# A change to a kernel

A Trainium2 kernel in raw Bass. Each change is traced through the code before it is run; then its result is given, and at the end why.

## The inputs

From the reference program:

~~~python
D_MODEL = 1024
BATCH = 1
SEQ = 512
DEPTH = 2
GRID_W = 64
CTX_LEN = 256
D_MIX = D_MODEL
D_FOURIER = D_MIX // 2
FOURIER_GROUPS = 8
FOURIER_GW = D_FOURIER // FOURIER_GROUPS
D_MLSTM = D_MIX - D_FOURIER
MLSTM_HEADS = 4
MLSTM_HD = D_MLSTM // MLSTM_HEADS
N_GATE = 4 * MLSTM_HEADS
D_IN = D_FOURIER + 2 * D_MLSTM + N_GATE
CONV_K = 3
CHUNK = 128
D_FF = 2816
N_MOD = 9
FFN_RES = 0.5
EPS = 1e-6
kernel_name = "hybrid_fourier_mlstm_macaron_dit"
_drawn_inputs = setup_inputs
def setup_inputs(seed: int = 0) -> dict:
    key = jax.random.key(seed)
    ks = jax.random.split(key, 20)
    nrm = lambda k, shape, s: jax.random.normal(k, shape, jnp.float32) * s
    forget_bias = jnp.linspace(3.0, 6.0, MLSTM_HEADS, dtype=jnp.float32)
    gb = nrm(ks[14], (DEPTH, 4, MLSTM_HEADS), 0.1)
    gb = gb + jnp.stack([jnp.zeros_like(forget_bias), forget_bias,
                         jnp.zeros_like(forget_bias), forget_bias])[None]
    return {
        "x": nrm(ks[0], (BATCH, SEQ, D_MODEL), 1.0),
        "c": nrm(ks[1], (BATCH, D_MODEL), 1.0),
        "ctx": nrm(ks[2], (BATCH, CTX_LEN, D_MODEL), 1.0),
        "c_ctx": nrm(ks[3], (D_MODEL,), 1.0),
        "w_ada": nrm(ks[4], (DEPTH, D_MODEL, N_MOD * D_MODEL), 0.5 * D_MODEL ** -0.5),
        "b_ada": nrm(ks[5], (DEPTH, N_MOD * D_MODEL), 0.02),
        "norm_w": 1.0 + nrm(ks[6], (DEPTH, 6, D_MODEL), 0.05),
        "w_ff_in": nrm(ks[7], (DEPTH, 2, D_MODEL, 2 * D_FF), D_MODEL ** -0.5),
        "w_ff_out": nrm(ks[8], (DEPTH, 2, D_FF, D_MODEL), D_FF ** -0.5),
        "w_in": nrm(ks[9], (DEPTH, D_MODEL, D_IN), D_MODEL ** -0.5),
        "w_fmix": nrm(ks[10], (DEPTH, FOURIER_GROUPS, FOURIER_GW, FOURIER_GW), FOURIER_GW ** -0.5),
        "conv_w": nrm(ks[11], (DEPTH, CONV_K, CONV_K, D_MLSTM), (CONV_K * CONV_K) ** -0.5),
        "conv_b": nrm(ks[12], (DEPTH, D_MLSTM), 0.02),
        "w_qkv": nrm(ks[13], (DEPTH, 3, MLSTM_HEADS, MLSTM_HD, MLSTM_HD), MLSTM_HD ** -0.5),
        "gate_b": gb,
        "mlstm_norm_w": 1.0 + nrm(ks[15], (DEPTH, D_MLSTM), 0.05),
        "w_out": nrm(ks[16], (DEPTH, D_MIX, D_MODEL), D_MIX ** -0.5),
    }
def setup_inputs(seed=0):
    import zlib
    import numpy as np
    out = dict(_drawn_inputs(seed))
    spreads = {}
    factors = {'conv_b': 3.072, 'mlstm_norm_w': 4.469}
    for name, (base, spread) in spreads.items():
        noise = np.random.default_rng([zlib.crc32(name.encode()), seed]).standard_normal(out[name].shape)
        drawn = base * np.exp(spread * noise) if base else spread * noise
        out[name] = __import__('jax').numpy.asarray(drawn.astype(out[name].dtype))
    for name, factor in factors.items():
        out[name] = (out[name] * factor).astype(out[name].dtype)
    return out
~~~

## The kernel

This version passes the check below. Parts that the changes do not touch are left out, as marked.

~~~python
from contextlib import ExitStack, contextmanager
import numpy as np
import concourse.bass as bass
from concourse import mybir
F32 = mybir.dt.float32
F32R = mybir.dt.float32r
BF16 = mybir.dt.bfloat16
ALU = mybir.AluOpType
ACT = mybir.ActivationFunctionType
AX_X = mybir.AxisListType.X
P = 128
D = 1024
KC = D // P
# ... lines 14 to 21 left out
GT = GW // P
SLOT = 2048
HB = 512
EPS = 1e-6
NEG = -1e30
# ... lines 27 to 36 left out
A_TRI = A_FW + 4 * P
# ... lines 38 to 121 left out
def build(nc, x_in, w_ada0, w_ada_t, c_row_in, w_ff_in, w_ff_out, w_in, w_gates, w_out, w_qkv, cvec_in, gate_b_in,
          b_col_in, nw_col_in, nw_out_in, convw_in, convb_in, hn_w_in, fmix_in, dft_l_in, dft_c_in, dft_g_in, tri_in, x_out, gate_out_rows, nm_store, out):
    ctx = ExitStack()
    with ctx:
# ... lines 126 to 135 left out
        arena = sb("arena", [P, XN + 2 * HG])
# ... lines 137 to 149 left out
        silu_row = sb("silu_row", [P, 2, D])
        ada_col = sb("ada_col", [P, 4, 2])
        gate_row = sb("gate_row", [P, 2, D])
        ident = sb("ident", [P, P])
        mask = sb("mask", [P, 2, P], BF16)
        ident_bf = sb("ident_bf", [P, P], BF16)
# ... lines 156 to 259 left out
        tri = at(A_TRI, 2 * P).rearrange("p (d t) -> p d t", d=2)
        xab = at(A_XAB, NT * P).rearrange("p (t n) -> p t n", t=NT)
        place = {"gate": A_GATE, "head": A_HEAD}
        def small(n, which="gate", end=A_DFTG):
# ... lines 264 to 302 left out
        S = {}
        for name in (
            "c_in silu_one row_spread x_late mod_made mod_act early_consts consts pool_consts ada0_used dve_consts "
            "c_late shift_mm shift_read shift_sb shift_cols scale_one xT_sb first_mod first_act first_hi first_lo "
            "w_raw0 w_raw1 w_hi w_lo w_used "
            "ada_raw ada_used c_row silu_row fin_read gate_cols row_mm gate_sb gate_st silu_c "
# ... lines 309 to 375 left out
        def mixer_act(act, sub, split_w, first_out, late_split, load_constants):
# ... lines 377 to 393 left out
            def split(s):
                split_w(n0 + s, (n0 + s) % 2, KC * 16 if s == 2 else SLOT)
# ... lines 396 to 452 left out
                    if a < 2:
                        to = dst[:, g * GW:g * GW + w]
                    else:
                        to = dst[:, g * GT:(g + 1) * GT, 0:HD]
                        src = src.rearrange("p (t n) -> p t n", n=P)
                    ins = nc.scalar.activation(to, src, ACT.Copy, scale=float(HD) ** -0.5 if a in (1, 2) else 1.0)
                ins.then_inc(S["qkv_sb"], 1)
            def weights(h, d):
                md = 2 * (4 * m + h) + d
                act.wait_ge(S["mb_mm"], md + 1)
                if h:
                    act.wait_ge(S["io_mm"], md - 1)
                for t in outs[0] + outs[1]:
                    col = scan_col(d, scan_k(d, t), h)
                    ins = nc.scalar.activation(wt[:, d, t, :], ps[:, max_bank[d] + t // GT, (t % GT) * P:(t % GT + 1) * P], ACT.Exp,
                                               bias=r_tok[:, col:col + 1])
                ins.then_inc(S["wt_sb"], 1)
            def deviation(h):
                act.wait_ge(S["hvar"], 4 * m + h + 1)
                nc.scalar.activation(den[:, 0, 0, 0:n_out], mv[:, 0:n_out, 1], ACT.Sqrt, bias=eps[:, 0:1]).then_inc(S["hstd"], 1)
            for h in range(HEADS):
                k = 4 * m + h
                project(h, 0)
                act.wait_ge(S["ab_mm"], k + 1)
                take(ab, ps[:, 6, 0:256], 1.0, "ab_sb")
                project(h, 1)
                act.wait_ge(S["xab_mm"], k + 1)
                ins = nc.scalar.activation(xab[:, 0:NTL, :].rearrange("p t n -> p (t n)"), ps[:, 6, :], ACT.Copy)
                if ctx_out:
                    ins = nc.scalar.activation(xab[:, NTL:NT, :].rearrange("p t n -> p (t n)"), ps[:, 7, 0:CTX], ACT.Copy)
                ins.then_inc(S["xab_sb"], 1)
                if h:
# ... lines 485 to 491 stand in the diff
                w0 = sub["groups"][0] * P
                turns = ps[:, 7, :].rearrange("p (a u) -> p u a", a=2)
                for g, u0, u1 in ((0, 0, w0 // 2), (1, w0 // 2, SEQ // 2)):
                    ins = nc.scalar.activation(mixT[:, g, h, 0:2 * (u1 - u0)].rearrange("p (u a) -> p u a", a=2), turns[:, u0:u1, :], ACT.Copy)
                if ctx_out:
                    ins = nc.scalar.activation(mixT[:, 1, h, P:GW], ps[:, 6, 0:CTX], ACT.Copy)
                ins.then_inc(S["f_sb"], 1)
                if h == HEADS - 1:
                    first_out(sub)
                weights(h, 1)
            deviation(HEADS - 1)
        def mixer_dve(dve, own, sub, split_w, first_out):
            m, n0, l = sub["mix"], sub["slot"], sub["l"]
            outs = head_tiles(sub)
            n_out = sum(sub["groups"])
            link = own.link
            g5 = g16.rearrange("p (t d b h) -> p t d b h", t=NT, d=2, b=2)
            v8 = lambda a: a.rearrange("p (d c) -> p d c", d=2)
            def split(s):
                split_w(n0 + s, (n0 + s) % 2, KC * 16 if s == 2 else SLOT)
            def conv(h):
                dve.wait_ge(S["win_evac"], 12 * m + h + 1)
                src = xmT[:, h, 0:SEQ].rearrange("p (r c) -> p r c", c=64)
                dst = convT[:, h, 0:SEQ].rearrange("p (r c) -> p r c", c=64)
                csrc, cdst = xmT[:, h, SEQ:TOK], convT[:, h, SEQ:TOK]
                w = convw[:, l, h, :]
                link(nc.vector.tensor_scalar(convT[:, h, :], xmT[:, h, :], w[:, 4:5], convb[:, l, h:h + 1], ALU.mult, ALU.add))
                def tap(o, s, k):
                    return nc.vector.scalar_tensor_tensor(out=o, in0=s, scalar=w[:, k:k + 1], in1=o, op0=ALU.mult, op1=ALU.add)
                R, C = SEQ // 64, 64
                for dy in (-1, 0, 1):
                    for dx in (-1, 0, 1):
# ... lines 524 to 533 left out
            def gates_abs():
                dve.wait_ge(S["g_tok"], m + 1)
                gv = g16.rearrange("p (a b h) -> p a b h", b=2, h=4)
                link(nc.vector.tensor_tensor(g16.rearrange("p (t j) -> p t j", t=NT), ps[:, 7, 0:96].rearrange("p (t j) -> p t j", t=NT),
                                             gate_b[:, l, :].unsqueeze(1).to_broadcast([P, NT, 16]), ALU.add))
                nc.vector.scalar_tensor_tensor(out=g_abs, in0=gv[:, :, 1, :], scalar=-1.0, in1=gv[:, :, 1, :], op0=ALU.mult,
# ... lines 540 to 555 left out
            def gates_max():
# ... lines 557 to 559 left out
                nc.vector.tensor_tensor_scan(cm_row[0:32], r_row[0:32], r_row[0:32], NEG, ALU.max, ALU.max)
                back = r_row[32:64, P - 1::-1]
                link(nc.vector.tensor_tensor_scan(cm_row[32:64, P - 1::-1], back, back, NEG, ALU.max, ALU.max))
            def gates_m():
# ... lines 564 to 566 left out
                for d in range(2):
                    for h in range(HEADS):
                        sl = slice(d * 32 + h, d * 32 + h + 21, 4)
                        ins = nc.vector.tensor_tensor_scan(m0[:, sl], rmax0[:, sl], btot0[:, sl], 0.0, ALU.max, ALU.add)
# ... lines 571 to 574 left out
            def gates_rows():
# ... lines 576 to 579 left out
                nc.vector.tensor_scalar(d_row[0:64], m_row[0:64], -1.0, cols[0:64, 0:1], ALU.mult, ALU.add)
                nc.vector.tensor_scalar(nm_split[0], m_row[0:64], -1.0, None, ALU.mult).then_inc(S["nm_hi"], 1)
                nc.vector.tensor_scalar(rw_row[0:64], r_row[0:64], cols[0:64, 1:2], None, ALU.subtract).then_inc(S["g_rows"], 1)
            def maxima_low():
                dve.wait_ge(S["nm_hi"], m + 1)
                nc.vector.scalar_tensor_tensor(out=nm_split[1], in0=m_row[0:64], scalar=-1.0, in1=nm_split[0].bitcast(F32),
                                               op0=ALU.mult, op1=ALU.subtract).then_inc(S["nm_lo"], 1)
            def gates_arg():
                dve.wait_ge(S["g_T"], m + 1)
                nc.vector.scalar_tensor_tensor(out=em_arg, in0=ps[:, 7, 0:64], scalar=-1.0, in1=b_tok, op0=ALU.mult,
# ... lines 590 to 609 left out
            def values(h, d):
                if d == 0:
                    dve.wait_ge(S["qkv_sb"], 4 * (4 * m + h) + 4)
                nc.vector.tensor_tensor(wv[:, d], vtok, wst[:, d, :, h].unsqueeze(2).to_broadcast([P, NT, HV]), ALU.mult).then_inc(S["wv_sb"], 1)
            def states(h, d):
# ... lines 615 to 618 left out
                for k in range(NT - 1):
                    col = scan_col(d, k, h)
                    ins = nc.vector.scalar_tensor_tensor(out=cst[:, d, k + 1, :], in0=cst[:, d, k, :], scalar=dec[:, col:col + 1],
                                                         in1=ps[:, 4 + k // 3, (k % 3) * HV:(k % 3 + 1) * HV],
                                                         op0=ALU.mult, op1=ALU.add)
# ... lines 624 to 626 left out
            def scores(h, d):
# ... lines 628 to 630 left out
                for g in range(2):
                    nt = len(outs[g])
                    wg = wt[:, d, g * GT:g * GT + nt, :].rearrange("p t n -> p (t n)")
                    ins = nc.vector.tensor_tensor(wg, wg, ps[:, g, 0:nt * P], ALU.mult)
                ins.then_inc(S["p_sb"], 1)
            def gather(h, d):
# ... lines 637 to 639 left out
                for g, nt, ng in parts:
                    ins = nc.vector.tensor_tensor(ng, ps[:, inter_bank[d] + g, 0:nt * HV].rearrange("p (t n) -> p t n", n=HV),
                                                  wi[:, d, g * GT:g * GT + nt, h].unsqueeze(2).to_broadcast([P, nt, HV]), ALU.mult)
# ... lines 643 to 648 left out
                for g, nt, ng in parts:
                    ins = nc.vector.tensor_tensor(ng, ng, ps[:, intra_bank[d] + g, 0:nt * HV].rearrange("p (t n) -> p t n", n=HV), ALU.add)
# ... lines 651 to 653 left out
            def combine(h):
# ... lines 655 to 657 left out
                link(nc.vector.scalar_tensor_tensor(out=den[:, 1, :, 0:n_out], in0=dn, scalar=-1.0, in1=dn, op0=ALU.mult, op1=ALU.max))
# ... lines 659 to 661 left out
                hs, back = hsum(h)[:, 0:n_out, :], num[:, 1, 0:n_out, 0:HD]
                own.mark(nc.vector.tensor_tensor(hs, num[:, 0, 0:n_out, 0:HD], rd[0], ALU.mult))
                link(nc.vector.tensor_tensor(back, back, rd[1], ALU.mult))
                link(nc.vector.tensor_tensor(hs, hs, back, ALU.add))
                for t in range(n_out):
                    ins = nc.vector.bn_stats(bn[:, t, :], hsum(h)[:, t, :])
                link(ins)
                for t in range(n_out):
                    ins = nc.vector.bn_aggr(mv[:, t, :], bn[:, t, :])
                ins.then_inc(S["hvar"], 1)
            def normed(h):
                dve.wait_ge(S["hstd"], 4 * m + h + 1)
                link(nc.vector.reciprocal(den[:, 0, 1, 0:n_out], den[:, 0, 0, 0:n_out]))
                for t in range(n_out):
                    ins = nc.vector.tensor_scalar(hsum(h)[:, t, :], hsum(h)[:, t, :], mv[:, t, 0:1], den[:, 0, 1, t:t + 1], ALU.subtract, ALU.mult)
                ins.then_inc(S["hn"], 1)
            def mixed(h):
                dve.wait_ge(S["hnT"], 4 * m + h + 1)
                for g in range(2):
                    w = sub["groups"][g] * P
                    mg = mixT[:, g, 4 + h, 0:w]
                    ins = nc.vector.scalar_tensor_tensor(out=mg, in0=ps[:, 6 + g, 0:w], scalar=hn_w[:, l, h:h + 1], in1=mg,
                                                         op0=ALU.mult, op1=ALU.mult)
                ins.then_inc(S["mix_done"], 1)
            dve.wait_ge(S["w_used"], 2 * (n0 + 7) + START)
            link(nc.vector.memset(vtok[:, :, HD:HV], 1.0))
            link(nc.vector.memset(cst[:, :, 0, :], 0.0))
            nc.vector.tensor_tensor(nm_pick, ident[0:16, 0:8], ident[0:16, 8:16], ALU.add).then_inc(S["nm_sel"], 1)
            dve.wait_ge(S["g_w"], m + 1)
            for h in range(HEADS):
                if h:
                    normed(h - 1)
                values(h, 0)
# ... lines 695 to 701 stand in the diff
                if h == HEADS - 1:
                    first_out(sub)
                states(h, 1)
                scores(h, 1)
                gather(h, 0)
                gather(h, 1)
                combine(h)
            normed(HEADS - 1)
            mixed(HEADS - 1)
        def head_out(pe, sub, h):
            mh = 4 * sub["mix"] + h
            n_out = sum(sub["groups"])
            gt = sub["groups"][0]
            pe.wait_ge(S["hn"], mh + 1)
            for t in range(n_out):
                ins = nc.tensor.transpose(ps[:, 6 + t // gt, (t % gt) * P:(t % gt + 1) * P], hsum(h)[:, t, :], ident[:])
            ins.then_inc(S["hnT"], 1)
        def mixer_pe(pe, sub, turn_late, banks_free):
            mm = nc.tensor.matmul
            m, n0 = sub["mix"], sub["slot"]
            outs = head_tiles(sub)
            n_out = sum(sub["groups"])
            ctx_out = n_out == NT
            def chunk(ch, groups):
                n = n0 + ch // 2 + (1 if ch >= 4 else 0)
                pe.wait_ge(S["w_lo"], n + 1 + START)
                if ch >= 4:
                    pe.wait_ge(S["win_evac"], 12 * m + ch - 2)
                hi = w_hi[n % 2][:].rearrange("p (k n) -> p k n", k=KC)
                lo = w_lo[n % 2][:].rearrange("p (k n) -> p k n", k=KC)
                c = ch % 2
                for k in range(KC):
                    for i, (w, xx) in enumerate(((hi, xn_hi), (hi, xn_lo), (lo, xn_hi))):
# ... lines 735 to 762 left out
            for t in range(NT):
                ins = nc.tensor.transpose(ps[:, 7, t * 16:t * 16 + 16], acc[0:16, t // GT, (t % GT) * P:(t % GT + 1) * P], ident[0:16, 0:16])
# ... lines 765 to 768 left out
            for d in range(2):
                mm(ps[:, 7, 96 + 32 * d:128 + 32 * d], tri[:, d, :], lfs[:, d].rearrange("p k h -> p (k h)"), start=True, stop=True)
# ... lines 771 to 773 left out
            nc.tensor.transpose(ps[0:64, 7, 224:352], r_tok, ident[:]).then_inc(S["g_rT"], 1)
            chunk(7, out_groups)
            pe.wait_ge(S["g_rmx"], m + 1)
            mm(ps[0:1, 7, 352:416], cols[0:64, 2:3], ident[0:64, 0:64], start=True, stop=True).then_inc(S["g_rr"], 1)
# ... lines 778 to 784 left out
            for i, row in enumerate((m_row, d_row, rw_row)):
                ins = nc.tensor.transpose(ps[:, 7, 64 * i:64 * i + 64], row[0:64], ident[0:64, 0:64])
# ... lines 787 to 805 left out
            def maxima(h, d):
# ... lines 807 to 814 left out
                for g in range(2):
                    nt = len(outs[g])
                    mm(ps[:, b0 + g, 0:nt * P], ident_bf[:], mask[:, d, :].unsqueeze(1).to_broadcast([P, nt, P]), start=True, stop=False)
# ... lines 818 to 915 left out
        def _(sp):
# ... lines 917 to 966 left out
            sp.dma_start(silu_row[:, 1, :], c_row_in[:, 1, :].to_broadcast([P, D])).then_inc(S["c_late"], 16)
# ... lines 968 to 970 left out
            for dst, src in ((nw_out[:], nw_out_in), (convw[:], convw_in), (convb[:], convb_in), (hn_w[:], hn_w_in), (tri, tri_in), (gate_b[:], gate_b_in)):
                sp.dma_start(dst, src).then_inc(S["consts"], 16)
# ... lines 973 to 1025 left out
        def _(pool):
            nc.gpsimd.memset(ones[:, 0:1], 1.0)
            nc.gpsimd.memset(eps, EPS)
            nc.gpsimd.memset(ident[:], 0.0).then_inc(S["pool_consts"], 1)
            pool.wait_ge(S["pool_consts"], 1)
            nc.gpsimd.affine_select(out=ident[:], in_=ident[:], compare_op=ALU.not_equal, fill=1.0, base=0,
                                    pattern=[[-1, P]], channel_multiplier=1).then_inc(S["pool_consts"], 1)
            steps = Count(pool, S["fold"])
            def fold(sub, h):
# ... lines 1035 to 1048 left out
                nc.gpsimd.tensor_tensor(t_[0], up, down2, ALU.add)
                nc.gpsimd.tensor_tensor(t_[1], down, up2, ALU.add)
                nc.gpsimd.tensor_tensor(t_[2], up, down2, ALU.subtract)
                nc.gpsimd.tensor_tensor(t_[3], down, up2, ALU.subtract)
                for i in range(2):
                    ins = nc.gpsimd.tensor_tensor(spare[i], at_tok(i * q, 1), at_tok(n + i * q, 1), ALU.add)
# ... lines 1055 to 1058 left out
                for i0, a, b, op in ((0, 0, 1, ALU.add), (n, 0, 1, ALU.subtract), (q, 2, 3, ALU.subtract), (n + q, 2, 3, ALU.add)):
# ... lines 1060 to 1064 left out
                if sum(sub["groups"]) == NT:
# ... lines 1066 to 1068 left out
                    steps.mark(nc.gpsimd.tensor_tensor(c2, cx[:, 1:P], cx[:, CTX - 1:P:-1], ALU.add))
# ... lines 1070 to 1077 left out
            def rebuild(sub):
                pool.wait_ge(S["xn_done"], sub["xn"])
                for kh in range(2):
                    hi, lo = x_block(sub, kh, 0)
                    nc.gpsimd.tensor_tensor(t_raw(sub, kh), hi.bitcast(F32), lo.bitcast(F32), ALU.add).then_inc(S["t_x"], 1)
            def sums(sub, q, par, first=False, second=False):
# ... lines 1084 to 1091 left out
                adds.link(nc.gpsimd.tensor_tensor(s21[:, 1, :], a21, a22, ALU.add))
# ... lines 1093 to 1116 left out
        def _(act):
            loop = plain_loop(act)
            def split_w(n, par, width=SLOT):
                if isinstance(n, int) and n >= N_SLOTS:
                    return
                act.wait_ge(S[f"w_raw{par}"], n * 8 + (16 - 8 * par))
                if not isinstance(n, int) or n >= 2:
                    act.wait_ge(S["w_used"], n * 2 - 2 + START)
                nc.scalar.activation(w_hi[par][:, 0:width], raw[par][:, 0:width], ACT.Copy).then_inc(S["w_hi"], 1)
# ... lines 1126 to 1136 left out
            def stage(sub, g, s):
# ... lines 1138 to 1146 left out
                if b is not None:
                    prenorm_scale(x0 + b, tiles[b], b)
# ... lines 1149 to 1158 left out
            def prenorm_scale(xi, t, i):
                act.wait_ge(S["rs2"], xi + 1)
                nc.scalar.activation(ys(i), x[:, t, :], ACT.Copy, scale=stat[:, i, 5:6]).then_inc(S["xs"], 1)
# ... lines 1162 to 1182 left out
            def late_scale(prev, sub, i):
                prenorm_scale(sub["xn"] - GT + i, tiles_of(prev)[1][i], i)
            def late_split(prev, sub, i):
                prenorm_split(sub["xn"] - GT + i, tiles_of(prev)[1][i], turn_bank((sub["l"], sub["j"]), i))
            def to_mixer(prev, sub):
# ... lines 1188 to 1194 left out
                split_w(n0 + 1, (n0 + 1) % 2)
# ... lines 1196 to 1199 left out
            def load_constants(sub):
                l, j = sub["l"], sub["j"]
                if sub["kind"] == "mix":
                    act.wait_ge(S["xn_done"], sub["xn"])
                    act.dma_start(qkv_w, w_qkv[l].rearrange("a h d e -> d a h e")).then_inc(S["mix_const"], 16)
                    for dst, src in ((fmix_w, fmix_in[l]), (dft_g, dft_g_in), (tri, tri_in)):
# ... lines 1206 to 1225 left out
            act.dma_start(silu_row[0:1, 0], c_row_in[:, 0]).then_inc(S["c_row"], 16)
# ... lines 1227 to 1229 left out
            nc.scalar.activation(silu_row[0:1, 0], silu_row[0:1, 0], ACT.Silu).then_inc(S["silu_one"], 1)
# ... lines 1231 to 1239 left out
            nc.scalar.activation(silu_row[:, 0, :], psum_tile(1), ACT.Copy).then_inc(S["silu_row"], 1)
            act.wait_ge(S["pool_consts"], 2)
            first_stat(0)
            first_stat(1)
            prenorm_scale(0, 0, 0)
            first_stat(2)
            prenorm_scale(1, 1, 1)
            prenorm_scale(2, 2, 2)
            turned_copy(0)
            split_w(0, 0)
# ... lines 1250 to 1252 left out
            for k in range(KC):
# ... lines 1254 to 1258 left out
                if k == 1:
                    split_w(1, 1)
                if k == 2:
                    act.wait_ge(S["c_late"], 16)
                    nc.scalar.activation(silu_row[:, 1, :], silu_row[:, 1, :], ACT.Silu).then_inc(S["silu_row"], 1)
            def gate_silu(sub, k, n, f, s, groups):
                act.wait_ge(S["w_used"], n * 2 + 2 + START)
                for part in in_parts(sub, groups):
                    b, col, _, wd = part
                    ins = nc.scalar.activation(gate_out(sub, f, part), ps[:, s * 4 + b, col:col + wd], ACT.Silu)
                ins.then_inc(S["silu"], 1)
            def lead(prev, sub):
# ... lines 1271 to 1277 left out
                def scale_(i):
                    if prev and i < late:
                        prenorm_scale(x0 + i, tiles[i], i)
                def split_(i):
                    if i < late:
                        prenorm_split(x0 + i, tiles[i], turn_bank((sub["l"], sub["j"]), i))
                if prev:
                    evacuate(prev, 1)
                split_w(n0 + 1, 1 - par0)
                stat_(0)
                stat_(1)
                scale_(0)
                scale_(1)
                gate_silu(sub, 0, n0, 0, 0, (0,))
                stat_(2)
                scale_(2)
                split_w(n0 + 2, par0)
                split_(0)
                split_(1)
                gate_silu(sub, 1, n0 + 1, 1, 1, (0,))
                split_w(n0 + 3, 1 - par0)
                split_(2)
                gate_silu(sub, 2, n0 + 2, 2, 0, (0,))
                split_w(n0 + 4, par0)
                gate_silu(sub, 3, n0 + 3, 3, 1, (0,))
            def late_turned(sub, i):
                act.wait_ge(S["xT"], GT + i + 1)
                act.wait_ge(S["mod_made"], 1 if i == 0 else 2)
                b = turn_bank((0, 0), i)
                for k in range(KC):
                    part = ps[:, b + k // 4, (k % 4) * P:(k % 4 + 1) * P]
                    s = 0 if i == 0 else 1
                    ins = nc.scalar.activation(part, part, ACT.Identity, scale=m_scale[:, k, s:s + 1], bias=m_shift[:, k, s:s + 1])
                ins.then_inc(S["mod_act"], 1)
                act.wait_ge(S["mod_act"], 1 if i == 0 else 2)
                act.sem_inc(S["modded"], 1)
            def first_lead(sub):
# ... lines 1315 to 1325 stand in the diff
                split_w(3, 1)
                late_turned(sub, 0)
                prenorm_split(*tile(0))
                prenorm_split(*tile(1))
                gate_silu(sub, 2, 2, 2, 0, (0,))
                split_w(4, 0)
                late_turned(sub, 2)
                prenorm_split(*tile(2))
                gate_silu(sub, 3, 3, 3, 1, (0,))
            def t_hi(sub, i, a):
                act.wait_ge(S["t_f"], 6 * sub["st"] + a)
                nc.scalar.activation(t_block(sub, i)[0], t_raw(sub, {1: 0, 3: 2, 2: 3, 4: 1}[i]), ACT.Copy).then_inc(S["t_hi"], 1)
            def pair_hi(sub, i, r, first=False):
                par0 = sub["slot"] % 2
                ins = nc.scalar.activation(pair_out(par0, i, 0), pair_raw(par0, i, raw[r], first), ACT.Copy)
                ins.then_inc(S["w_hi" if i == 3 else "q_hi"], 1)
            def copy_out(sub, i, bank_):
                nc.scalar.activation(fast_tmp(sub, i), ps[:, bank_, 0:sub["wide"]], ACT.Copy).then_inc(S["snap"], 1)
            def fast_in(sub):
                n0, st = sub["slot"], ST * sub["st"]
                par0, n1 = n0 % 2, n0 + 2 * LEAD
                for k, n, f, s in tail_steps(sub):
                    if k < 2 * LEAD - 1:
                        split_w(n + 1, (par0 + s + 1) % 2)
                    else:
                        act.wait_ge(S[f"w_raw{par0}"], n1 * 8 + (16 - 8 * par0))
                        act.wait_ge(S["w_used"], 2 * (n1 - 1) + START)
                        pair_hi(sub, 0, par0)
                        act.wait_ge(S["s_sum"], 2 * st + 1)
                        pair_hi(sub, 1, par0, first=True)
                    gate_silu(sub, k, n, f, s, (1,))
                    if k == LEAD + 1:
                        t_hi(sub, 2, 5)
# ... lines 1359 to 1368 left out
                for q, s in fast_steps(sub, loop, 0):
# ... lines 1370 to 1387 left out
                    else:
                        split_w(n + 1, par0)
# ... lines 1390 to 1403 left out
            for sub in SUBS:
# ... lines 1405 to 1415 left out
                else:
                    to_mixer(prev, sub)
                    mixer_act(act, sub, split_w, first_out, lambda i: late_split(prev, sub, i), load_constants)
                for g in range(len(sub["groups"])):
# ... lines 1420 to 1430 left out
                    for s, n, par, what, st in out_steps(sub, g, loop, 0):
                        more = not (isinstance(s, int) and s == sub["k_slots"] - 1)
                        ahead = (pb + par + 1) % 2
                        if sub["kind"] == "mix" and g and 0 < s < sub["groups"][0]:
                            prenorm_scale(sub["xn"] + s, s, s)
                        if more:
                            hj(sub, g, s * 2 + 2, n * 2 + 2, 2 * ahead)
                        if sub["kind"] == "ffn" or g or s:
                            split_w(n + 1, ahead)
                        if more:
                            hj(sub, g, s * 2 + 3, n * 2 + 3, 2 * ahead + 1)
                        if sub["kind"] == "mix" and g and s == 0:
                            prenorm_scale(sub["xn"], 0, 0)
# ... lines 1444 to 1459 left out
        def _(dve):
# ... lines 1461 to 1463 left out
            def split_w(n, par, width=SLOT):
                if isinstance(n, int) and n >= N_SLOTS:
                    return
                dve.wait_ge(S["w_hi"], n + 1)
                if not isinstance(n, int) or n >= 2:
                    dve.wait_ge(S["w_used"], n * 2 - 2 + START)
                nc.vector.tensor_tensor(w_lo[par][:, 0:width], raw[par][:, 0:width], w_hi[par][:, 0:width].bitcast(F32),
                                        ALU.subtract).then_inc(S["w_lo"], 1)
# ... lines 1472 to 1477 left out
            def unit(count, half, u):
# ... lines 1479 to 1482 left out
                for s in range(n_streams):
                    dve.wait_ge(S["ada_used"], count * 2 + (s + START))
                    ins = nc.vector.scalar_tensor_tensor(out=junk[:], in0=acc[:].rearrange("p a n -> p (a n)"), scalar=1.0,
                                                         in1=silu_row[:, s, :], op0=ALU.mult, op1=ALU.mult,
# ... lines 1487 to 1490 left out
            def add_bias(h, hl, src):
                bias = b_col[:, bass.ds(h * 4, 4)].unsqueeze(2).to_broadcast([P, 4, 2])
                dst = vecs[:, bass.ds(hl, 1), :, :].rearrange("p a c s -> p (a c) s")
                nc.vector.tensor_tensor(dst, src, bias, ALU.add).then_inc(S["fin_read"], 1)
# ... lines 1495 to 1497 left out
            def gate_cols(sub):
# ... lines 1499 to 1502 left out
                nc.vector.scalar_tensor_tensor(out=half, in0=half, scalar=0.5 if sub["kind"] == "ffn" else 1.0, in1=nw, op0=ALU.mult,
                                               op1=ALU.mult).then_inc(S["gate_cols"], 1)
            def make_mod(l, j):
# ... lines 1506 to 1508 left out
                own.link(nc.vector.scalar_tensor_tensor(
                    out=m_scale[:], in0=vecs[:, h + 2:h + 4].rearrange("p a c s -> p (a c) s"), scalar=1.0,
                    in1=nw_col[:, l, j, :].unsqueeze(2).to_broadcast([P, KC, 2]), op0=ALU.add, op1=ALU.mult))
# ... lines 1512 to 1514 left out
            def prenorm_mod(xi, t, b):
# ... lines 1516 to 1518 left out
                own.link(nc.vector.tensor_tensor(tile, tile, m_scale[:, :, s].unsqueeze(2).to_broadcast([P, KC, P]), ALU.mult))
                nc.vector.tensor_tensor(tile, tile, m_shift[:, :, s].unsqueeze(2).to_broadcast([P, KC, P]),
                                        ALU.add).then_inc(S["modded"], 1)
# ... lines 1522 to 1526 left out
            def residual(sub, g, i):
                dve.wait_ge(S["y_sq"], sub["y"] + g * sub["groups"][0] + i + 1)
                t = tiles_of(sub)[g][i]
                nc.vector.tensor_tensor(ys(i), psum_tile(i), gate_row[:, 0 if t < NTL else 1, :], ALU.mult).then_inc(S["gated"], 1)
# ... lines 1531 to 1533 left out
                nc.vector.scalar_tensor_tensor(out=x[:, t, :], in0=ys(i), scalar=stat[:, i, 2:3], in1=x[:, t, :],
                                               op0=ALU.mult, op1=ALU.add).then_inc(S["x_new"], 1)
# ... lines 1536 to 1552 left out
            def to_mixer(prev, sub):
# ... lines 1554 to 1560 left out
                split_w(n0 + 1, (n0 + 1) % 2)
# ... lines 1562 to 1580 left out
            def scale_part(k, s):
                dve.wait_ge(S["scale_raw"][k], 16)
                if parts:
                    dve.wait_ge(S["ada0_used"], len(parts))
                parts.append((k, s))
                nc.vector.scalar_tensor_tensor(out=junk[:], in0=scale_unit(k), scalar=1.0, in1=silu_row[:, s, :], op0=ALU.mult,
                                               op1=ALU.mult, accum_out=scale_sum[:, k, s:s + 1]).then_inc(S["ada0_used"], 1)
            def first_low(k):
                dve.wait_ge(S["first_hi"], k + 1)
                nc.vector.tensor_tensor(xn_lo[:, k, 0:GW], xT_first[:, k, :], xn_hi[:, k, 0:GW].bitcast(F32), ALU.subtract).then_inc(S["first_lo"], 1)
            turned = set()
            def shift_rows(i):
                dve.wait_ge(S["shift_mm"], 4 * i + 4)
                nc.vector.tensor_copy(shift_sb[:, i, :], ps[0:2, 6 + i, :]).then_inc(S["shift_sb"], 1)
            def shift_cols(i):
                if i in turned:
                    return
                turned.add(i)
                dve.wait_ge(S["shift_cols"], i + 1)
                bias = b_col[:, 4 * i:4 * i + 4].unsqueeze(2).to_broadcast([P, 4, 2])
                nc.vector.tensor_tensor(m_shift[:, 4 * i:4 * i + 4, :], ps[:, 6 + i, 0:8].rearrange("p (c s) -> p c s", s=2), bias,
                                        ALU.add).then_inc(S["shift_read"], 1)
                dve.wait_ge(S["shift_read"], i + 1)
            dve.wait_ge(S["early_consts"], 16 * 2)
            nc.vector.tensor_scalar(scale_bias, b_col[:, KC:2 * KC], 1.0, None, ALU.add).then_inc(S["scale_one"], 1)
            for t in range(GT):
                prenorm_rs(t, t)
            dve.wait_ge(S["silu_row"], 1)
            dve.wait_ge(S["scale_one"], 1)
            shift_rows(0)
            for k in range(KC):
                scale_part(k, 0)
                dve.wait_ge(S["ada0_used"], len(parts))
                own.link(nc.vector.scalar_tensor_tensor(out=scale_col[:, k, 0:1], in0=scale_sum[:, k, 0:1], scalar=scale_bias[:, k:k + 1],
# ... lines 1615 to 1627 stand in the diff
            for name in ("modded", "xn_hi", "xn_done"):
                dve.sem_inc(S[name], GT)
            def gate_mul(sub, k, f, s, groups):
                dve.wait_ge(S["silu"], k + (sub["proj"] + 1))
                for part in in_parts(sub, groups):
                    b, col, _, wd = part
                    hd = gate_out(sub, f, part)
                    ins = nc.vector.tensor_tensor(hd, hd, ps[:, s * 4 + b + 1, col:col + wd], ALU.mult)
                ins.then_inc(S["h_done"], 1)
            def lead(prev, sub):
                n0, late = sub["slot"], sub["late"]
                par0, x0 = n0 % 2, sub["xn"] - late
                tiles = tiles_of(prev)[1] if prev else list(range(GT, NT))
                def rs_(i):
                    if prev and i < late:
                        prenorm_rs(x0 + i, i)
                def mod_(i):
                    if i < late:
                        prenorm_mod(x0 + i, tiles[i], turn_bank((sub["l"], sub["j"]), i))
                def lo_(i):
                    if i < late:
                        prenorm_lo(x0 + i, tiles[i], turn_bank((sub["l"], sub["j"]), i))
                if prev:
                    evacuate(prev, 1)
                split_w(n0 + 1, 1 - par0)
                rs_(0)
                rs_(1)
                mod_(0)
                rs_(2)
                mod_(1)
                gate_mul(sub, 0, 0, 0, (0,))
                split_w(n0 + 2, par0)
                lo_(0)
                lo_(1)
                gate_mul(sub, 1, 1, 1, (0,))
                mod_(2)
                split_w(n0 + 3, 1 - par0)
                lo_(2)
                gate_mul(sub, 2, 2, 0, (0,))
                split_w(n0 + 4, par0)
# ... lines 1668 to 1686 stand in the diff
                nc.vector.tensor_tensor(m_scale[:, :, 1], scale_col[:, :, 1], nw_col[:, 0, 0, :], ALU.mult).then_inc(S["mod_made"], 1)
                dve.wait_ge(S["mod_made"], 2)
                dve.sem_inc(S["fin_read"], 4)
                split_w(3, 1)
                prenorm_lo(GT, GT, bank[0])
                prenorm_mod(GT + 1, GT + 1, bank[1])
                prenorm_lo(GT + 1, GT + 1, bank[1])
                gate_mul(sub, 2, 2, 0, (0,))
# ... lines 1695 to 1700 stand in the diff
                nc.vector.tensor_scalar(mask[:], tri, -1.0, -NEG, ALU.add, ALU.mult).then_inc(S["dve_consts"], 1)
            def t_add(sub, a, out, in0, in1, op):
                if a > 1:
                    dve.wait_ge(S["t_f"], 6 * sub["st"] + a - 1)
                nc.vector.tensor_tensor(t_raw(sub, out), in0, in1, op).then_inc(S["t_f"], 1)
            def t_lo(sub, i, a):
                hi, lo = t_block(sub, i)
                dve.wait_ge(S["t_hi"], 4 * sub["st"] + a)
                nc.vector.tensor_tensor(lo, t_raw(sub, {1: 0, 3: 2, 2: 3, 4: 1}[i]), hi.bitcast(F32), ALU.subtract).then_inc(S["t_lo"], 1)
            def pair_lo(sub, q, i, r, first=False):
                par0, tq = sub["slot"] % 2, q + ST * sub["st"]
                if i == 3:
                    dve.wait_ge(S["w_hi"], q + (sub["slot"] + 2 * LEAD + 1))
                else:
                    dve.wait_ge(S["q_hi"], tq * 3 + (i + 1))
                ins = nc.vector.tensor_tensor(pair_out(par0, i, 1), pair_raw(par0, i, raw[r], first),
                                              pair_out(par0, i, 0).bitcast(F32), ALU.subtract)
                ins.then_inc(S["w_lo" if i == 3 else "q_lo"], 1)
            def fast_in(sub):
                n0, st = sub["slot"], ST * sub["st"]
                par0, n1 = n0 % 2, n0 + 2 * LEAD
                dve.wait_ge(S["xn_done"], sub["xn"])
                for i in range(2):
                    hi, lo = x_block(sub, i, 1)
                    t_add(sub, i + 1, 2 + i, hi.bitcast(F32), lo.bitcast(F32), ALU.add)
                for k, n, f, s in tail_steps(sub):
                    if k < 2 * LEAD - 1:
                        split_w(n + 1, (par0 + s + 1) % 2)
                    else:
                        pair_lo(sub, 0, 0, par0)
                        pair_lo(sub, 0, 1, par0, first=True)
                    if k == LEAD:
                        dve.wait_ge(S["t_x"], 2 * sub["st"] + 1)
                        t_add(sub, 3, 0, t_raw(sub, 2), t_raw(sub, 0), ALU.subtract)
                        t_add(sub, 4, 2, t_raw(sub, 3), t_raw(sub, 2), ALU.subtract)
                    if k == LEAD + 1:
                        dve.wait_ge(S["t_x"], 2 * sub["st"] + 2)
# ... lines 1738 to 1741 left out
                    gate_mul(sub, k, f, s, (1,))
# ... lines 1743 to 1749 left out
                for q in range(ST):
# ... lines 1751 to 1759 left out
                    nc.vector.tensor_tensor(g_h, g_h, ps[:, d, 0:w], ALU.add).then_inc(S["c11"], 1)
# ... lines 1761 to 1763 left out
                        unit(*units[0])
                    dve.wait_ge(S["snap"], tq * 3 + 3)
                    dve.wait_ge(S["prod"], tq * 6 + 5)
                    nc.vector.tensor_tensor(p5, p5, ps[:, a, 0:w], ALU.add).then_inc(S["c22"], 1)
                    if not last:
                        pair_lo(sub, q + 1, 1, r)
                    else:
                        split_w(n + 1, par0)
                    dve.wait_ge(S["prod"], tq * 6 + 6)
                    nc.vector.tensor_tensor(u_h, u_h, ps[:, b, 0:w], ALU.add).then_inc(S["c12"], 1)
                    if not last:
                        pair_lo(sub, q + 1, 2, r)
                    elif not sub["final"]:
                        first_out(sub)
                    if len(units) > 1:
                        unit(*units[1])
                    dve.wait_ge(S["silu11"], tq + 1)
                    dve.wait_ge(S["w_used"], n * 2 + 2 + START)
                    nc.vector.tensor_tensor(fast_out(sub, 0, f), g_h, ps[:, a, 0:w], ALU.mult)
                    dve.wait_ge(S["silu"], n - n0 + (sub["proj"] + 1))
                    dve.wait_ge(S["c22"], tq + 1)
                    nc.vector.tensor_tensor(fast_out(sub, 1, f), u_h, p5, ALU.mult).then_inc(S["h_done"], 1)
                    if not last:
                        pair_lo(sub, q + 1, 3, r)
            prev = None
            for sub in SUBS:
                l, j, n0 = sub["l"], sub["j"], sub["slot"]
                par0 = n0 % 2
                if sub["kind"] == "ffn":
                    if prev:
                        lead(prev, sub)
                    else:
                        first_lead(sub)
# ... lines 1797 to 1802 stand in the diff
                if sub["next"]:
                    gate_cols(sub)
                    make_mod(*sub["next"])
                for g in range(len(sub["groups"])):
                    nb = n0 + sub["in_slots"] + g * sub["k_slots"]
                    q0 = sub["hj"] + g * 2 * sub["k_slots"]
                    pb = nb % 2
                    if g or sub["final"]:
                        for c in range(2):
                            hj(sub, g, c, q0 + c, 2 * nb + c, 2 * pb + c)
                    if g == 1:
                        evacuate(sub, 0)
                        if sub["kind"] == "mix":
                            prenorm_rs(sub["xn"], 0)
                    done = 0
                    for s, n, par, what, st in out_steps(sub, g, own.loop, 0):
                        more = not (isinstance(s, int) and s == sub["k_slots"] - 1)
                        ahead = (pb + par + 1) % 2
                        if more:
                            hj(sub, g, s * 2 + 2, s * 2 + (q0 + 2), n * 2 + 2, 2 * ahead)
                        if sub["kind"] == "ffn" or g or s:
                            split_w(n + 1, ahead)
                        if more:
                            hj(sub, g, s * 2 + 3, s * 2 + (q0 + 3), n * 2 + 3, 2 * ahead + 1)
                        if what is not None:
                            unit(*what)
                        if st is not None:
                            stage(sub, 0, st)
                            done = st + 1
                if sub["final"]:
                    evacuate(sub, 0)
                for s in range(done, norm_stages(sub, 0)):
                    stage(sub, 0, s)
# ... lines 1836 to 1839 left out
        def _(pe):
# ... lines 1841 to 1916 left out
            def gate_rows(sub, b):
# ... lines 1918 to 1921 left out
                nc.tensor.transpose(ps[0:2 * KC, b, 0:P], vecs[:, h:h + 2].rearrange("p a c s -> p (a c s)"), ident[:]).then_inc(S["row_mm"], 1)
            def turn(xi, i, rows, b=6, before=0):
# ... lines 1924 to 1928 left out
                for c in range(KC):
                    ins = nc.tensor.transpose(ps[:, b + c // 4, (c % 4) * P:(c % 4 + 1) * P], ys(i)[:, c * P:(c + 1) * P], ident[:])
                ins.then_inc(S["xT"], 1)
            pe.wait_ge(S["pool_consts"], 2)
# ... lines 1933 to 1938 left out
            def shift_turn(i):
                pe.wait_ge(S["shift_sb"], i + 1)
                for u in range(4):
                    ins = nc.tensor.transpose(ps[:, 6 + i, 2 * u:2 * u + 2], shift_sb[:, i, u * P:(u + 1) * P], ident[0:2, 0:2])
# ... lines 1943 to 1956 left out
            for hf in range(2):
                ins = mm(ps[:, 2 + hf, :], ones[0:1, 0:1].to_broadcast([1, P]), silu_row[0:1, 0, hf * HB:(hf + 1) * HB], start=True, stop=True)
# ... lines 1959 to 2061 left out
def kernel(x, c, ctx, c_ctx, w_ada, b_ada, norm_w, w_ff_in, w_ff_out, w_in, w_fmix, conv_w, conv_b, w_qkv, gate_b,
# ... lines 2063 to 2092 left out
    tri = np.stack([np.triu(np.ones((P, P), np.float32)), np.tril(np.ones((P, P), np.float32))], 1)
    arrays = {
# ... lines 2095 to 2118 left out
        "tri_in": np.ascontiguousarray(tri),
# ... lines 2120 to 2129 left out
~~~

## The check

Each version is built for the chip and then run in the instruction-level simulator with its race detector on. The run must end, and the outputs must be finite and agree with the reference within bounds. A version can fail by a data race, a semaphore race, a deadlock, NaN or inf, wrong values, a read of memory that it has not written, or a refusal by the build. The simulator fills memory that was never written with NaN and refuses most reads of bytes that still belong to an earlier tile.

## Change 1, to the kernel above

~~~diff
--- before.py
+++ after.py
@@ -485,7 +485,7 @@
                     deviation(h - 1)
                 project(h, 2)
                 project(h, 3)
-                if h == 2:
+                if h == 0:
                     split(8)
                 weights(h, 0)
                 act.wait_ge(S["f_mm"], k + 1)
@@ -695,7 +695,7 @@
                 values(h, 1)
                 if h:
                     mixed(h - 1)
-                if h == 2:
+                else:
                     split(8)
                 states(h, 0)
                 scores(h, 0)
@@ -1315,11 +1315,11 @@
                 tile = lambda i: (GT + i, GT + i, turn_bank((0, 0), i))
                 act.wait_ge(S["x_late"], 16 * (NT - GT))
                 prenorm_stat(GT, GT, GT)
+                prenorm_scale(GT, GT, GT)
+                gate_silu(sub, 0, 0, 0, 0, (0,))
+                split_w(2, 0)
+                gate_silu(sub, 1, 1, 1, 1, (0,))
                 prenorm_stat(GT + 1, GT + 1, GT + 1)
-                prenorm_scale(GT, GT, GT)
-                split_w(2, 0)
-                gate_silu(sub, 0, 0, 0, 0, (0,))
-                gate_silu(sub, 1, 1, 1, 1, (0,))
                 prenorm_stat(GT + 2, GT + 2, GT + 2)
                 prenorm_scale(GT + 1, GT + 1, GT + 1)
                 prenorm_scale(GT + 2, GT + 2, GT + 2)
@@ -1615,13 +1615,16 @@
                                                         in1=nw_col[:, 0, 0, k:k + 1], op0=ALU.add, op1=ALU.mult))
                 shift_cols(k // 4)
                 dve.sem_inc(S["first_mod"], 1)
-                if k:
+                if k and k != 3:
                     first_low(k - 1)
                 if k == 2:
                     dve.wait_ge(S["w_lo"], 1 + START)
                     split_w(1, 1)
+                    first_low(2)
                 if k == 3:
                     shift_rows(1)
+                    dve.wait_ge(S["silu_row"], 2)
+                    scale_part(0, 1)
             first_low(KC - 1)
             nc.vector.tensor_copy(m_scale[:, :, 0:1], scale_col[:, :, 0:1]).then_inc(S["mod_made"], 1)
             dve.wait_ge(S["first_lo"], KC)
@@ -1668,19 +1671,18 @@
                 gate_mul(sub, 3, 3, 1, (0,))
             def first_lead(sub):
                 bank = [turn_bank((0, 0), i) for i in range(GT)]
-                dve.wait_ge(S["silu_row"], 2)
-                scale_part(0, 1)
                 scale_part(1, 1)
                 prenorm_rs(GT, GT)
-                scale_part(2, 1)
+                for k in range(2, 4):
+                    scale_part(k, 1)
+                gate_mul(sub, 0, 0, 0, (0,))
+                split_w(2, 0)
+                gate_mul(sub, 1, 1, 1, (0,))
+                for k in range(4, 6):
+                    scale_part(k, 1)
                 prenorm_rs(GT + 1, GT + 1)
-                split_w(2, 0)
-                gate_mul(sub, 0, 0, 0, (0,))
-                gate_mul(sub, 1, 1, 1, (0,))
-                for k in range(3, 5):
-                    scale_part(k, 1)
                 prenorm_rs(GT + 2, GT + 2)
-                for k in range(5, KC):
+                for k in range(6, KC):
                     scale_part(k, 1)
                 dve.wait_ge(S["ada0_used"], 2 * KC)
                 own.link(nc.vector.tensor_tensor(scale_col[:, :, 1], scale_sum[:, :, 1], scale_bias, ALU.add))
@@ -1695,6 +1697,7 @@
                 split_w(4, 0)
                 prenorm_lo(GT + 2, GT + 2, bank[2])
                 gate_mul(sub, 3, 3, 1, (0,))
+            def make_consts():
                 dve.wait_ge(S["consts"], 16 * 6)
                 dve.wait_ge(S["pool_consts"], 2)
                 nc.vector.tensor_copy(ident_bf[:], ident[:])
@@ -1797,6 +1800,8 @@
                     if sub["final"]:
                         gate_cols(sub)
                     fast_in(sub)
+                    if not prev:
+                        make_consts()
                 else:
                     to_mixer(prev, sub)
                     mixer_dve(dve, own, sub, split_w, first_out)
~~~

### Trace

1. The diff, hunk by hunk.
 - ACT mixer: `split(8)` moves from `h == 2` to `h == 0`. Touches raw, `w_hi`, semaphores w_raw, w_used, w_hi.
 - DVE mixer: the same move. Touches `w_lo`, semaphore w_lo.
 - ACT `first_lead`: `gate_silu` 0, `split_w(2, 0)` and `gate_silu` 1 now precede `prenorm_stat(GT + 1, ...)`.
 - DVE start loop: `first_low(2)` moves into k = 2, and `scale_part(0, 1)` into k = 3 behind the silu_row wait.
 - DVE `first_lead`: scale parts, `gate_mul` 0 and 1 and `split_w(2, 0)` are reordered.
 - The mask code becomes `make_consts()`. Touches `tri`, `mask`, `ident_bf`, semaphores consts, pool_consts, dve_consts.
 - The call to `make_consts()` is placed after the first `fast_in(sub)`.

2. `split(8)`. Can the two engines disagree about the slot? Both call `split_w(n0 + 8, n0 % 2, SLOT)` at h = 0. ACT waits `w_used` for 2(n0+8)-2+START = 2(n0+7)+START, then increments w_hi. DVE waits w_hi n0+9. The DVE mixer already has `dve.wait_ge(S["w_used"], 2 * (n0 + 7) + START)` ahead of its head loop, so the used count is due by then. ACT meets the split after `project(0, 3)`. DVE meets it after `values(0, 1)`, whose qkv_sb wait of 4(4m)+4 needs only ACT's projections, which come before ACT's split. No cycle appears in the printed lines. The load of that raw slot is in omitted lines.

3. ACT and DVE `first_lead`. Is there a circular wait?
 - ACT: stat GT, scale GT (needs rs2 from DVE), silu 0, split 2, silu 1, stat GT+1, stat GT+2, scales.
 - DVE: part (1,1), rs GT, parts 2 and 3, mul 0, split 2, mul 1, parts 4 and 5, rs GT+1, rs GT+2, parts 6 and 7.
 - DVE's rs GT needs only ACT's stat GT. mul 0 needs silu 0; `split_w(2, 0)` needs w_hi 3, which ACT makes after silu 0; mul 1 needs silu 1. rs GT+1 and GT+2 need stats that ACT issues without first waiting for them. Every dependence points backwards, so this closes.

4. The start loop. Are all `first_low` calls still made once? k=1: 0. k=2: 1, then 2. k=3: none. k=4: 3. k=5: 4. k=6: 5. k=7: 6. Then `first_low(KC - 1)` = 7. That is eight, in order, so first_lo still reaches KC. `first_low(2)` waits first_hi 3; DVE has already raised first_mod to 3 earlier in the same trip, so ACT can deliver it.

5. `scale_part(0, 1)` at k = 3 waits silu_row 2. ACT makes that in its own k = 2 trip, which needs c_late and, at most on the printed lines, DVE progress already made, since first_mod stands at 4. `junk` is guarded by `dve.wait_ge(S["ada0_used"], len(parts))`. parts is 4 before that call, 5 after, and 6 after the k=4 call. The totals are 8 for s=0 and, for s=1, 1 + 1 + 2 + 2 + 2 = 8, so the wait for `2 * KC` = 16 is met exactly.

6. `make_consts`: where do its inputs live? `ident` is a separate `sb` tensor and survives. `tri = at(A_TRI, 2 * P)` shares the addressing with the mixer's `xab`. A single array is declared as `arena = sb("arena", [P, XN + 2 * HG])`, which by its names holds the normalised input plus two groups of FFN hidden values. The definition of `at` and the offset `A_FW` are left out, so the position must come from how `tri` is used.

7. Does `tri` lie in the XN part? In the unchanged code the mask is read after `prenorm_lo(GT + 2, GT + 2, bank[2])`, when both groups of xn have been written; a tri there would already be destroyed. Also, `load_constants` waits `xn_done` and only then DMAs `tri`, which would destroy the mixer's own input. So `tri` is in the hidden part.

8. Does the first FFN overwrite that part before the new read? The mixer's `load_constants` fetches `(tri, tri_in)` again for each mixer, mix 0 included. That is needed only if the FFN destroys the first copy; SP's early copy serves the mask alone. The tail `gate_mul(sub, k, f, s, (1,))` and then `fast_out(sub, 0, f)` and `fast_out(sub, 1, f)` fill the hidden values of both groups. Before the change, only the lead `gate_mul` 0 to 3 of group 0 stood ahead of the mask read. Now all of `fast_in` does.

9. Which effect comes first? The writer of `tri` is `sp.dma_start(dst, src).then_inc(S["consts"], 16)`, the fifth of six. The wait that orders it before DVE's later work was `dve.wait_ge(S["consts"], 16 * 6)` at the end of `first_lead`. It is now inside `make_consts`, after `fast_in`. So DVE's `fast_out` writes and ACT's hidden writes reach the same bytes with no printed wait on that DMA's completion.
 Could SP's later weight loads order it? The Trainium skill's DMA page says that DMAs through the same engine or queue are not ordered and that the completion semaphore is the ordering available. The write of `tri` and the hidden writes are therefore unordered, write against write.

10. Supposing the DMA lands early, what does the mask hold? `tensor_scalar(mask[:], tri, -1.0, -NEG, ALU.add, ALU.mult)` would compute (h - 1)·1e30 from hidden values instead of 0 or -1e30. `maxima` puts that mask, through a matmul with `ident_bf`, into the `max_bank` banks that `weights` passes to Exp, so exponents are ruined. This is a second fault, met after the first. The printed part of `make_consts` also has no wait between the `fast_out` writes on DVE and the read of `tri`. The VectorE page says the drain does not make a same-engine read after write safe, so the latest hidden chunks would be exposed too.

11. Could a hidden waiter on dve_consts turn this into a hang? An ACT or PE wait on dve_consts inside the first FFN, ahead of work that DVE's `fast_in` needs, would close a cycle. The visible ACT lines of `fast_in` have none, and the visible uses of `mask` and `ident_bf` are in the mixer's `maxima`. Not established.

12. Weighing. The split move, the start loop and the lead order close on their counts. The `make_consts` move removes the completion wait that kept SP's `tri` load ahead of the hidden values stored over the same arena bytes, and it reads `tri` after those stores. The unordered DMA write against the FFN writes is met first, with a ruined mask behind it. The aliasing is inferred from uses, since the offsets are left out. The forecast is a reported data race; wrong values are next in line if something unprinted orders the load.

Verdict before the run: it fails with a data race (chance of passing: 7 in 100).

### Result

The version failed with a data race.

~~~text
RaceCondition: Single-core race (core 0)
READ(arena) without proper synchronization with prior op WRITE(arena) which is DVE instruction #312, but this READ is only synchronized with DVE instructions through #310.
Prior Instruction I-4801 : DVE TensorTensor wait:S[s_w_used]>=53 out=[dt.float32@arena_set+20352:[[29184, 128], [1, 384]]] in=[dt.float32@gate_row_set+768:[[2048, 128], [1, 384]], dt.float32@ps_set+3584:[[4096, 128], [1, 384]]] op=AluOpType.mult 
Current Instruction I-4808 : DVE TensorScalarPtr out=[dt.bfloat16@mask_set:[[256, 128], [1, 256]]] in=[dt.float32@arena_set+20480:[[29184, 128], [1, 256]], -1, 1000000000000000000000000000000] op0=AluOpType.add reverse0=False op1=AluOpType.mult reverse1=False apply_transpose=False is_tensor_scalar_addr=False is_scalar_tensor_tensor=False is_tensor_tensor_scan=False negate_second_output=False  update:S[s_dve_consts]++1
~~~

## Trying a fix

Step 10 found it: `make_consts` (I-4808, writing `mask`) reads `tri` at arena 20480 to 20735. DVE #312 (I-4801), inside `fast_in`, writes 20352 to 20735, and the read is synchronized only through #310. A wait would deliver hidden values, so the call must precede `fast_in`.

~~~diff
--- before.py
+++ after.py
@@ -1800,7 +1800,7 @@
                     if sub["final"]:
                         gate_cols(sub)
-                    fast_in(sub)
                     if not prev:
                         make_consts()
+                    fast_in(sub)
                 else:
                     to_mixer(prev, sub)
~~~

The mask is again read from `tri` after the six constant loads and before any hidden value of `fast_in` lands there, as in the passing kernel; later DVE writes stand behind the `consts` wait. The split, start-loop and lead reorderings stay. The start code ran up to this read without a report. The main risk is `split(8)` at head 0, which the first fault kept from being reached; its printed counts close, so a pass is likely. Chance of passing: 87 in 100.

The patched version passed the check.

The run bears out a mask read ahead of `fast_in(sub)`; the patched version was not run on a chip. The try's "must precede `fast_in`" is stricter than needed: the read has only to be complete before the store that overwrites `tri`, which is I-4801. The patch cures the fault without an added wait. It gives up the placement of the mask code after `fast_in` and keeps the other reorderings, none of which a run tested alone. A call at the end of `first_lead`, after `gate_mul` 3, would serve as well.

## Why change 1 failed

The deciding rule, from the VectorE page, is that the DRAIN after every DVE op does not make a same-engine read after write safe. Beneath it is a liveness fault. Before the change, the place at the end of `first_lead` protected the read.

A fully stale read would still find `tri`, but `fast_out(sub, 1, f)` and the `ident_bf` copy intervene, and one intervening DVE op removes staleness, so a chip would be expected to build the mask from hidden values.

The trace in hindsight. The cause was reached: steps 7, 8 and 10 place `tri` in the hidden region and the read after its overwrite. The leading pair was wrong. Step 9's "therefore unordered" does not follow while many waits are left out, and the run gave no such report. Its claim that ACT's hidden writes reach the same bytes is not shown either: the reported writer is DVE's `fast_out(sub, 0, f)`, and the tail `gate_silu(sub, k, n, f, s, (1,))` that is printed for ACT in `fast_in` is for group 1. Step 12's "The unordered DMA write against the FFN writes is met first" is false: the run reported the mask read, which step 10 had as second. Steps 6 to 8 inferred the position from uses; the message settles it. Steps 2 to 5 keep their counts, and the same edits stand in the patched version, which passed. Step 2 misplaces one wait: `values` waits on `qkv_sb` only under `if d == 0`, so that wait is in `values(0, 0)`, not in `values(0, 1)`; it still precedes the split, and the conclusion stands.

To carry over. When a constant-building step is moved later, check that its source buffer still holds the constant: here a shared arena region is refilled by `fast_out` before the read, so a completion wait alone would not suffice.
